# A change to a kernel

A Trainium2 kernel in Tile. Each change is traced through the code before it is run; then its result is given, and at the end why.

## The inputs

From the reference program:

~~~python
D_MODEL = 1024
BATCH = 1
SEQ = 1024
DEPTH = 1
HEAD_DIM = 64
DIL_PAIRS = ((128, 1), (512, 4), (2048, 16))
N_DIL_GROUPS = len(DIL_PAIRS)
HEADS_PER_DIL_GROUP = 4
N_DIL_HEADS = N_DIL_GROUPS * HEADS_PER_DIL_GROUP
DIL_WIDTH = N_DIL_HEADS * HEAD_DIM
DIL_OUT_WIDTH = HEADS_PER_DIL_GROUP * HEAD_DIM
N_FOX_HEADS = 8
FOX_WIDTH = N_FOX_HEADS * HEAD_DIM
FOX_BLOCK = 128
N_BRANCHES = 2
D_FF = -(-8 * D_MODEL // (3 * 256)) * 256
RMS_EPS = 1e-6
NEG_INF = -1e30
ATTN_SCALE = HEAD_DIM ** -0.5
IN_COLS = 3 * DIL_WIDTH + 3 * FOX_WIDTH + N_FOX_HEADS + N_BRANCHES * D_MODEL
kernel_name = 'hybrid_dilated_fox_gated_block'
_drawn_inputs = setup_inputs
def setup_inputs(seed: int = 0) -> dict:
    key = jax.random.key(seed)
    ks = jax.random.split(key, 13)
    f32 = jnp.float32
    def dense(k, shape, fan_in, gain=1.0):
        return jax.random.normal(k, shape, f32) * (gain * fan_in ** -0.5)
    return {
        'x': jax.random.normal(ks[0], (BATCH, SEQ, D_MODEL), f32),
        'norm_mix_g': 1.0 + 0.01 * jax.random.normal(ks[1], (DEPTH, D_MODEL), f32),
        'w_in': dense(ks[2], (DEPTH, D_MODEL, IN_COLS), D_MODEL),
        'b_fgt': jax.random.uniform(ks[3], (DEPTH, N_FOX_HEADS), f32, 1.0, 4.0),
        'b_gate': 0.01 * jax.random.normal(ks[4], (DEPTH, N_BRANCHES * D_MODEL), f32),
        'w_dil_out': dense(ks[5], (DEPTH, DIL_OUT_WIDTH, D_MODEL), DIL_OUT_WIDTH),
        'w_fox_out': dense(ks[6], (DEPTH, FOX_WIDTH, D_MODEL), FOX_WIDTH),
        'w_out': dense(ks[7], (DEPTH, D_MODEL, D_MODEL), D_MODEL),
        'norm_ffn_g': 1.0 + 0.01 * jax.random.normal(ks[8], (DEPTH, D_MODEL), f32),
        'w_ffn_in': dense(ks[9], (DEPTH, D_MODEL, 2 * D_FF), D_MODEL),
        'w_ffn_down': dense(ks[10], (DEPTH, D_FF, D_MODEL), D_FF),
        'norm_final_g': 1.0 + 0.01 * jax.random.normal(ks[11], (D_MODEL,), f32),
    }
def setup_inputs(seed=0):
    import zlib
    import numpy as np
    out = dict(_drawn_inputs(seed))
    spreads = {}
    factors = {'norm_mix_g': 8.0, 'b_gate': 30.178, 'norm_ffn_g': 34.111, 'norm_final_g': 31.996}
    for name, (base, spread) in spreads.items():
        noise = np.random.default_rng([zlib.crc32(name.encode()), seed]).standard_normal(out[name].shape)
        drawn = base * np.exp(spread * noise) if base else spread * noise
        out[name] = __import__('jax').numpy.asarray(drawn.astype(out[name].dtype))
    for name, factor in factors.items():
        out[name] = (out[name] * factor).astype(out[name].dtype)
    return out
~~~

## The kernel

This version passes the check below. Parts that the changes do not touch are left out, as marked.

~~~python
from contextlib import ExitStack
import concourse.bass as bass
import concourse.tile as tile
from concourse import bass_isa, mybir
from concourse.masks import make_identity
from concourse._compat import with_exitstack
F32 = mybir.dt.float32
F32R = mybir.dt.float32r
I32 = mybir.dt.int32
AF = mybir.ActivationFunctionType
ALU = mybir.AluOpType
PSUM = bass.MemoryType.PSUM
P = 128
D = 1024
S = 1024
KT = D // P
NT = S // P
HALF = 512
DH = 64
SCALE = DH ** -0.5
EPS = 1e-6
DIL_W = 768
FOX_W = 512
# ... lines 24 to 26 left out
DFF = 2816
NFF = DFF // P
NEG = -1e30
BIG = 1e33
SLOPES = [2.0 ** (-8.0 * k / 12.0) for k in range(1, 13)]
class Pair:
    def __init__(self, hi, lo):
        self.hi, self.lo = hi, lo
    def __getitem__(self, idx):
        return Pair(self.hi[idx], self.lo[idx])
@with_exitstack
def layer_kernel(
# ... lines 39 to 53 left out
):
# ... lines 55 to 57 left out
    def pool_of(name, bufs, side="left"):
        return tc.tile_pool(name=name, bufs=bufs, side=side, reuse_waits="tile")
    wpool = ctx.enter_context(tc.tile_pool(name="wpool", bufs=2))
    cpool = ctx.enter_context(tc.tile_pool(name="cpool", bufs=1))
    small = ctx.enter_context(tc.tile_pool(name="small", bufs=4))
    right = ctx.enter_context(tc.tile_pool(name="right", bufs=1, side="right")).tile([P, 88], F32, name="right")
    nc.gpsimd.memset(right[:], 0.0)
    h_ctx = pool_of("hpool", 1)
    hpool = h_ctx.__enter__()
    psd = ctx.enter_context(tc.tile_pool(name="psd", bufs=6, space=PSUM))
    psf = ctx.enter_context(tc.tile_pool(name="psf", bufs=2, space=PSUM))
    dpool = ctx.enter_context(tc.tile_pool(name="dpool", bufs=1, space=bass.MemoryType.DRAM))
    o_dram = dpool.tile([6, P, S], F32, name="o_dram")
    uid = [0]
    def nm(s):
        uid[0] += 1
        return f"{s}_{uid[0]}"
    def pd():
        return psd.tile([P, HALF], F32, tag="d", name=nm("pd"))
    def split(hi, lo, src):
        nc.scalar.activation(out=hi, in_=src, func=AF.Copy)
        nc.vector.tensor_tensor(out=lo, in0=src, in1=hi.bitcast(F32), op=ALU.subtract)
    def mm3(psum, w, m, start, stop):
        nc.tensor.matmul(psum, w.hi, m.hi, start=start, stop=False)
        nc.tensor.matmul(psum, w.hi, m.lo, start=False, stop=False)
        last_mm[0] = nc.tensor.matmul(psum, w.lo, m.hi, start=False, stop=stop)
    last_mm = [None]
    last_w = [None]
    def load_w(src, kt, n, tag="w", bufs=2, pool=None, chunk=None, rpool=None, rbufs=2, shared=0, between=None):
        pool = pool or wpool
        row = -(-n // P) * P
        hi = pool.tile([P, kt, row], F32R, tag=tag + "h", name=nm("wh"), bufs=bufs)
        lo = pool.tile([P, kt, row], F32R, tag=tag + "l", name=nm("wl"), bufs=bufs)
        chunk = chunk or n
        for c0 in range(0, n, chunk):
            cs = slice(c0, min(n, c0 + chunk))
            own = rpool and c0 >= shared
            raw = (rpool if own else wpool).tile([P, kt, cs.stop - c0], F32, tag="wr", name=nm("wr"),
                                                 bufs=rbufs if own else 2)
            last_w[0] = nc.sync.dma_start(out=raw[:], in_=src[:, cs].rearrange("(k p) c -> p k c", p=P))
            if between and c0 == chunk:
                between()
            split(hi[:, :, cs], lo[:, :, cs], raw[:])
        return Pair(hi, lo)
    nc.scalar.preload_act_table_set("natural_log_exp_and_others")
    ident = cpool.tile([P, P], F32, name="ident")
    make_identity(nc, ident[:])
    ones = cpool.tile([P, P], F32, name="ones")
    epst = cpool.tile([P, 1], F32, name="epst")
    nc.gpsimd.memset(epst[:], EPS)
    def load_gain(pool, g):
        t = pool.tile([P, D], F32, tag="gain", name=nm("gain"), bufs=1)
        nc.scalar.dma_start(out=t[:], in_=g.broadcast_to([P, D]))
        return t
    def rstd(ss, by_sqrt):
        def tiny(n):
            return small.tile([P, 1], F32, tag=n, name=nm(n))
        y, t, v, r = tiny("y"), tiny("t"), tiny("v"), tiny("r")
        nc.vector.tensor_scalar(out=v[:], in0=ss[:], scalar1=1.0 / D, scalar2=EPS,
                                op0=ALU.mult, op1=ALU.add)
        if by_sqrt:
            nc.scalar.activation(out=t[:], in_=ss[:], func=AF.Sqrt, scale=1.0 / D, bias=epst[:])
# ... lines 120 to 130 left out
    def norm_transpose(xt, gain, hT, col, pool, by_sqrt, bufs=2):
        hn = pool.tile([P, D], F32, tag="hn", name=nm("hn"), bufs=bufs)
        ss = small.tile([P, 1], F32, tag="ss", name=nm("ss"))
# ... lines 134 to 137 left out
        for k0 in range(0, KT, 4):
            pt = psf.tile([P, HALF], F32, tag="f", name=nm("pt"))
# ... lines 140 to 144 left out
    def projT1(w, h2, evac, hh):
        pt = pd()
        for k in range(KT):
            mm3(pt[:], w[:, k], h2[hh][:, k], k == 0, k == KT - 1)
        evac(hh, pt)
    def projT(w, h2, evac, kt=KT):
        pt = [pd(), pd()]
        for k in range(kt):
            for hh in range(2):
                m = h2[hh][:, k]
                nc.tensor.matmul(pt[hh][:], w.hi[:, k], m.hi, start=(k == 0), stop=False)
                nc.tensor.matmul(pt[hh][:], w.hi[:, k], m.lo, start=False, stop=False)
            for hh in range(2):
                m = h2[hh][:, k]
                nc.tensor.matmul(pt[hh][:], w.lo[:, k], m.hi, start=False, stop=(k == kt - 1))
        for hh in range(2):
            evac(hh, pt[hh])
    hT_t = hpool.tile([P, 2, KT, S], F32R, name="hT_t")
    hT_all = Pair(hT_t[:, 0], hT_t[:, 1])
    hT = [hT_all[:, :, hh * HALF:(hh + 1) * HALF] for hh in range(2)]
    g_dram = dpool.tile([2 * KT, P, S], F32, name="g_dram")
    fqk_dram = dpool.tile([2, 4, P, S], F32, name="fqk_dram")
    vf_dram = dpool.tile([NT, P, FOX_W], F32, name="vf_dram")
    dqk_dram = dpool.tile([2, 3, 2, P, S], F32, name="dqk_dram")
    vd_dram = dpool.tile([3, NT, P, 256], F32, name="vd_dram")
    STR = ((1, 4, 8), (1, 8, 8))
    def view(t, r):
        return t.rearrange("p (i r) -> p r i", r=r)
    def ahead(pool, c0, dst, dl=1, sc=1.0):
        pf = [psf.tile([P, HALF], F32, tag="f", name=nm("pf")) for _ in range(2)]
        w = load_w(w_in[:, c0:c0 + P], KT, P)
        for hh in range(2):
            for k in range(KT):
                mm3(pf[hh][:], w[:, k], hT[hh][:, k], k == 0, k == KT - 1)
        n = HALF // dl
        st = pool.tile([P, dl, S // dl], F32, tag="fst", name=nm("fst"), bufs=2)
        for hh in range(2):
            nc.scalar.activation(out=st[:, :, hh * n:(hh + 1) * n], in_=view(pf[hh][:], dl), func=AF.Copy, scale=sc)
        nc.scalar.dma_start(out=dst, in_=st[:].rearrange("p r i -> p (r i)"))
    def dil_cols(u, g, a):
        return a * DIL_W + g * 256 + u * P
    TWOS = [[(0, g, a) for g in range(2)] for a in range(2)]
    BESIDE = [(0, 2, 0), (0, 2, 1)] + [(1, g, a) for g in range(3) for a in range(2)]
    B11, B21 = hT[0][:, :4], hT[0][:, 4:]
    B12, B22 = hT[1][:, :4], hT[1][:, 4:]
    def raw_w(src):
        t = wpool.tile([P, KT, P], F32, tag="wr", name=nm("wr"), bufs=2)
        nc.sync.dma_start(out=t[:], in_=src.rearrange("(k p) c -> p k c", p=P))
        return t
    def pair_of(raw, k=KT, pool=None, tag="w", bufs=2):
        pool = pool or wpool
        w = Pair(pool.tile([P, k, P], F32R, tag=tag + "h", name=nm("wh"), bufs=bufs),
                 pool.tile([P, k, P], F32R, tag=tag + "l", name=nm("wl"), bufs=bufs))
        split(w.hi[:], w.lo[:], raw)
        return w
    def left_side(pool, rg, ru, bufs):
        g1, g2, u1, u2 = rg[:, :4], rg[:, 4:], ru[:, :4], ru[:, 4:]
        A1 = pair_of(rg[:])
        s12 = pool.tile([P, KT, P], F32, tag="s", name=nm("s12"), bufs=2)
        nc.gpsimd.tensor_tensor(out=s12[:, :4], in0=u1, in1=u2, op=ALU.add)
        nc.gpsimd.tensor_tensor(out=s12[:, 4:], in0=s12[:, :4], in1=g1, op=ALU.subtract)
        S12 = pair_of(s12[:], KT, pool, "s12", bufs)
        s34 = pool.tile([P, KT, P], F32, tag="s", name=nm("s34"), bufs=2)
        nc.gpsimd.tensor_tensor(out=s34[:, :4], in0=g1, in1=u1, op=ALU.subtract)
        nc.gpsimd.tensor_tensor(out=s34[:, 4:], in0=g2, in1=s12[:, 4:], op=ALU.subtract)
        S34 = pair_of(s34[:], KT, pool, "s34", 1)
        return A1, S12, S34, pair_of(u2, 4, pool, "a22", 2)
    def prod(bank, a, b, first=False):
        for k in range(4):
            w, m = a[:, k], b[:, k]
            for n, (p, q) in enumerate(((w.hi, m.hi), (w.hi, m.lo), (w.lo, m.hi))):
                last_mm[0] = nc.tensor.matmul(bank[:], p, q, start=first and k == 0 and n == 0,
                                              stop=k == 3 and n == 2, skip_group_check=True)
    def projections(pool, T, c, dst, dls, sc):
        T1, T2, T3, T4 = T
        A1, S12, S34, A22 = left_side(pool, *[raw_w(w_in[:, c0:c0 + P]) for c0 in c], 1)
        b1, b2, b3 = pd(), pd(), pd()
        o1, o2 = [pool.tile([P, dl, S // dl], F32, tag="qo", name=nm("qo"), bufs=3) for dl in dls]
        n1, n2 = [HALF // dl for dl in dls]
        cc, v2, v3 = [pool.tile([P, HALF], F32, tag=n, name=nm(n), bufs=1) for n in ("cc", "v2", "v3")]
        def copy(out, bank, r=1):
            nc.scalar.activation(out=out, in_=view(bank[:], r), func=AF.Copy, scale=sc)
        def join(out, bank, other, r=1):
            p, q = view(bank[:], r), view(other[:], r)
            if sc == 1.0:
                nc.vector.tensor_tensor(out=out, in0=p, in1=q, op=ALU.add)
            else:
                nc.vector.scalar_tensor_tensor(out=out, in0=p, scalar=sc, in1=q, op0=ALU.mult, op1=ALU.add)
        flat = view(cc[:], 1), view(v2[:], 1), view(v3[:], 1)
        prod(b1, A1[:, :4], B11, True)
        copy(flat[0], b1)
        prod(b2, S12[:, 4:], T2, True)
        join(flat[1], b2, cc)
        prod(b1, A1[:, 4:], B21)
        copy(o1[:, :, :n1], b1, dls[0])
        prod(b2, S34[:, :4], T3)
        join(flat[2], b2, cc)
        prod(b3, S12[:, :4], T1, True)
        join(o2[:, :, n2:], b3, v3, dls[1])
        prod(b2, A22, T4)
        join(o2[:, :, :n2], b2, cc, dls[1])
        prod(b3, S34[:, 4:], B22)
        join(o1[:, :, n1:], b3, v2, dls[0])
        for o, d in zip((o2, o1), dst[::-1]):
            nc.gpsimd.dma_start(out=d, in_=o[:].rearrange("p r i -> p (r i)"))
    LAG = 3
# ... lines 251 to 254 left out
    def finish(pool, po, den, o):
        dn = pool.tile([P, HALF], F32, tag="den", name=nm("den"), bufs=1)
        rn = pool.tile([P, HALF], F32, tag="rc", name=nm("rc"), bufs=1)
        nc.scalar.activation(out=rn[:], in_=den[:], func=AF.Ln)
        nc.scalar.activation(out=rn[:], in_=rn[:], func=AF.Exp, scale=-1.0)
        nc.vector.tensor_tensor(out=dn[:], in0=den[:], in1=rn[:], op=ALU.mult)
        nc.vector.scalar_tensor_tensor(out=dn[:], in0=dn[:], scalar=2.0, in1=rn[:],
                                       op0=ALU.subtract, op1=ALU.mult)
        nc.vector.scalar_tensor_tensor(out=o, in0=po[:], scalar=-1.0, in1=dn[:],
                                       op0=ALU.mult, op1=ALU.mult)
    def turns(ops):
        done = []
        for two in zip(*ops[::-1]):
            for o, a, b in two:
                def mm():
                    return nc.tensor.matmul(o, a, b, start=True, stop=True)
                if len(done) < 2:
                    done.append(mm())
                else:
                    with tc.issue_after(done[0].ins), tc.issue_after(done[1].ins):
                        mm()
    lf = cpool.tile([P, NT, 8], F32, name="lf")
    negc = cpool.tile([P, NT, 8], F32, name="negc")
    with pool_of("foxv", 2) as vpool:
        xts = []
        def load_x():
            i = len(xts)
            if i < NT:
                xts.append(vpool.tile([P, D], F32, tag="xt", name=nm("xt"), bufs=4))
                nc.sync.dma_start(out=xts[i][:], in_=x[i * P:(i + 1) * P, :])
# ... lines 285 to 287 left out
        bg = cpool.tile([P, 16], F32, name="bg")
        bf = cpool.tile([P, 8], F32, name="bf")
# ... lines 290 to 295 left out
        def values(i):
            hh, c = divmod(i * P, HALF)
            st = vpool.tile([P, FOX_W], F32, tag="vst", name=nm("vst"), bufs=2)
            n = 256 if i < 2 else FOX_W
            for c0 in range(0, FOX_W, n):
                pv = pd()
                for k in range(KT):
                    mm3(pv[:, :n], hT[hh][:, k, c:c + P], wv[:, k, c0:c0 + n], k == 0, k == KT - 1)
                nc.vector.tensor_copy(st[:, c0:c0 + n], pv[:, :n])
            nc.gpsimd.dma_start(out=vf_dram[i], in_=st[:])
# ... lines 306 to 312 left out
    with pool_of("comb1", 1) as tpool:
        hl = tpool.tile([P, 2, 4, 4, HALF], F32R, name="tT1")
        T1, T2, T3, T4 = T = [Pair(hl[:, 0, i], hl[:, 1, i]) for i in range(4)]
        def form(k0):
            ks = slice(k0, k0 + 2)
            f1, f2, f3, f4 = [wpool.tile([P, 2, HALF], F32, tag=t, name=nm("f"), bufs=2)
                              for t in ("wh", "wh", "wl", "wl")]
            def vec(out, p, q, op=ALU.subtract):
                nc.vector.tensor_tensor(out=out[:], in0=p[:], in1=q[:], op=op)
            def back(out, b):
                vec(out, b.hi[:, ks].bitcast(F32), b.lo[:, ks].bitcast(F32), ALU.add)
            def keep(t, f):
                split(t.hi[:, ks], t.lo[:, ks], f[:])
            back(f3, B11)
            back(f2, B12)
            back(f4, B22)
            vec(f1, f2, f3)
            keep(T1, f1)
            vec(f2, f4, f2)
            keep(T3, f2)
            vec(f4, f4, f1)
            keep(T2, f4)
            back(f3, B21)
            vec(f3, f3, f4)
            keep(T4, f3)
        with pool_of("dilv", 1) as vpool:
            w12 = Pair(*[vpool.tile([P, KT, 512], F32R, name=nm("wv"), bufs=1) for _ in range(2)])
            w0 = Pair(*[vpool.tile([P, KT, 264], F32R, name=nm("wv"), bufs=1) for _ in range(2)])
            for w, cols in ((w0, [(2 * DIL_W, 128, 0), (2 * DIL_W + 128, 128, 128), (FGT0, 8, 256)]),
                            (w12, [(2 * DIL_W + 256 + i * P, P, i * P) for i in range(4)])):
                for c0, n, at in cols:
                    raw = wpool.tile([P, KT, n], F32, tag="wr" if n == P else "wf", name=nm("wr"), bufs=2 if n == P else 1)
                    nc.sync.dma_start(out=raw[:], in_=w_in[:, c0:c0 + n].rearrange("(k p) c -> p k c", p=P))
                    split(w.hi[:, :, at:at + n], w.lo[:, :, at:at + n], raw[:])
            for g0, w, n in ((0, w0, 264), (1, w12, 512)):
                for tt in range(NT):
                    pv = pd()
                    for k in range(KT):
                        st = hT_all[:, k, tt * P:(tt + 1) * P] if g0 == 0 else hT_all[:, k, tt::8]
                        mm3(pv[:, :n], st, w[:, k, :n], k == 0, k == KT - 1)
                    st = vpool.tile([P, 512], F32, tag="vst", name=nm("vst"), bufs=2)
                    m = n // 256 * 256
                    nc.scalar.activation(out=st[:, :m], in_=pv[:, :m], func=AF.Copy)
                    if g0 == 0:
                        nc.vector.tensor_tensor(out=lf[:, tt, :], in0=pv[:, 256:264], in1=bf[:], op=ALU.add)
                        nc.scalar.dma_start(out=vd_dram[0, tt], in_=st[:, :m])
                    else:
                        nc.scalar.dma_start(out=vd_dram[1:3, tt].rearrange("g p c -> p g c"),
                                            in_=st[:].rearrange("p (g c) -> p g c", g=2))
            form(0)
            form(2)
        with pool_of("cums", 1) as cums:
            upper = cums.tile([P, P], F32, name="upper", bufs=1)
            nc.gpsimd.memset(upper[:], 1.0)
            nc.gpsimd.affine_select(out=upper[:], in_=upper[:], compare_op=ALU.is_ge, fill=0.0, base=0,
                                    pattern=[[1, P]], channel_multiplier=-1)
            az = cums.tile([P, NT * 8], F32, name="az", bufs=1)
            u = cums.tile([P, NT * 8], F32, name="u", bufs=1)
            t1 = cums.tile([P, NT * 8], F32, name="t1", bufs=1)
            z = lf[:].rearrange("p a b -> p (a b)")
            nc.vector.tensor_scalar(out=t1[:], in0=z, scalar1=-1.0, scalar2=None, op0=ALU.mult)
            nc.vector.tensor_tensor(out=az[:], in0=z, in1=t1[:], op=ALU.min)
            nc.scalar.activation(out=az[:], in_=az[:], func=AF.Exp)
            nc.vector.tensor_scalar(out=u[:], in0=az[:], scalar1=1.0, scalar2=None, op0=ALU.add)
            nc.vector.tensor_scalar(out=t1[:], in0=u[:], scalar1=-1.0, scalar2=None, op0=ALU.add)
            nc.vector.tensor_tensor(out=az[:], in0=az[:], in1=t1[:], op=ALU.subtract)
            nc.vector.reciprocal(out=t1[:], in_=u[:])
            nc.vector.tensor_tensor(out=az[:], in0=az[:], in1=t1[:], op=ALU.mult)
            nc.scalar.activation(out=u[:], in_=u[:], func=AF.Ln)
            nc.vector.tensor_tensor(out=az[:], in0=az[:], in1=u[:], op=ALU.add)
            nc.vector.scalar_tensor_tensor(out=z, in0=z, scalar=0.0, in1=az[:],
                                           op0=ALU.min, op1=ALU.subtract)
            pc = pd()
            nc.tensor.matmul(pc[:, 0:64], upper[:], z, start=True, stop=True)
            nc.tensor.matmul(pc[:, 64:128], ones[:], z, start=True, stop=True)
            tot = cums.tile([P, NT, 8], F32, name="tot", bufs=1)
            nc.vector.tensor_copy(tot[:], pc[:, 64:128].rearrange("p (a b) -> p a b", a=NT))
            for i in range(1, NT - 1):
                nc.vector.tensor_tensor(out=tot[:, i, :], in0=tot[:, i, :], in1=tot[:, i - 1, :], op=ALU.add)
            nc.vector.tensor_scalar(out=negc[:, 0, :], in0=pc[:, 0:8], scalar1=-1.0, scalar2=None,
                                    op0=ALU.mult)
            nc.vector.scalar_tensor_tensor(out=negc[:, 1:, :],
                                           in0=pc[:, 8:64].rearrange("p (a b) -> p a b", b=8), scalar=-1.0,
                                           in1=tot[:, 0:NT - 1, :], op0=ALU.mult, op1=ALU.subtract)
        with pool_of("proj", 1) as upool:
            for pr in range(0, 4, 2):
                for a in range(2):
                    c0 = FOX0 + a * FOX_W + pr * P
                    projections(upool, T, (c0, c0 + P), [fqk_dram[a, pr + i] for i in range(2)], (1, 1), 1.0)
            for two in TWOS:
                projections(upool, T, [dil_cols(*t) for t in two], [dqk_dram[t] for t in two],
                            [STR[a][g] for u, g, a in two], (SCALE, 1.0)[two[0][2]])
    f_ctx = pool_of("ahead", 1, side="right")
    fpool = f_ctx.__enter__()
    with pool_of("fox", 1) as spool:
        vf = spool.tile([P, NT, 4, 2, DH], F32, name="vf", bufs=1)
        nc.gpsimd.dma_start(out=vf[:].rearrange("p t a b d -> p t (a b d)"), in_=vf_dram.rearrange("t p c -> p t c"))
        def fox_qk(pool, ql, pr):
            qx = [pool.tile([P, S], F32R, tag=f"qx{e}", name=nm("qx"), bufs=1) for e in range(2)]
            kx = [pool.tile([P, S], F32R, tag=f"kx{e}", name=nm("kx"), bufs=1) for e in range(2)]
            for a, xs, sc in ((0, qx, SCALE), (1, kx, 1.0)):
                for e in range(2):
                    raw = pool.tile([P, S], F32, tag="qraw", name=nm("qraw"), bufs=2)
                    for at in half:
                        nc.sync.dma_start(out=raw[at, :], in_=fqk_dram[a, pr, half[e], :])
                    nc.scalar.activation(out=xs[e][:], in_=raw[:], func=AF.Copy, scale=sc)
                    rows = half[e] if a == 0 else half[1 - e]
                    hi = xs[e][rows, :].bitcast(F32)
                    if a == 0:
                        nc.vector.scalar_tensor_tensor(out=ql[e][rows, :], in0=raw[rows, :], scalar=sc, in1=hi,
                                                       op0=ALU.mult, op1=ALU.subtract)
                    else:
                        nc.vector.tensor_tensor(out=xs[e][rows, :], in0=raw[rows, :], in1=hi, op=ALU.subtract)
            return qx, ql, kx
        def fox_scores(pool, qk, h, b):
            qx, ql, kx = qk
            e = h % 2
            nj = 4 * b + 4
            width = [HALF - P * max(0, j - 4 * b) for j in range(nj)]
            off = [sum(width[:j]) for j in range(nj + 1)]
            L = pool.tile([P, off[nj]], F32, tag=f"L{b}", name=nm("L"), bufs=2)
            Mx = pool.tile([P, HALF], F32, tag="Mx", name=nm("Mx"), bufs=4)
            for j in range(nj):
# ... lines 436 to 438 left out
                kj = kx[e][:, j * P:(j + 1) * P]
                nc.tensor.matmul(pt[:, HALF - n:], kj, qx[e][:, qs], start=True, stop=False)
                nc.tensor.matmul(pt[:, HALF - n:], kj, ql[e][:, qs], start=False, stop=True)
                Lj = L[:, off[j]:off[j + 1]]
                c0 = HALF - width[j]
                nc.scalar.activation(out=Lj, in_=pt[:, c0:], func=AF.Identity,
                                     bias=negc[:, j, h:h + 1])
                if j >= 4 * b:
                    nc.gpsimd.affine_select(out=Lj[:, :P], in_=Lj[:, :P], compare_op=ALU.is_ge,
                                            fill=NEG, base=0, pattern=[[1, P]], channel_multiplier=-1)
                if j == 0:
                    if b == 0:
                        nc.vector.tensor_copy(Mx[:, :P], Lj[:, :P])
                else:
                    prev = L[:, c0:HALF] if j == 1 else Mx[:, c0:]
                    nc.vector.tensor_tensor(out=Mx[:, c0:], in0=prev, in1=Lj, op=ALU.max)
            nc.gpsimd.partition_all_reduce(Mx[:], Mx[:], P, bass_isa.ReduceOp.max)
            return L, Mx, width, off
        def fox_exp(sc, b):
# ... lines 458 to 460 left out
            for j0, j1 in runs:
# ... lines 462 to 464 left out
                if n == 1:
                    nc.vector.tensor_tensor(out=Lr, in0=Lr, in1=Mx[:, c0:], op=ALU.subtract)
                else:
                    L3 = Lr.rearrange("p (a c) -> p a c", a=n)
                    nc.vector.tensor_tensor(out=L3, in0=L3,
                                            in1=Mx[:].unsqueeze(1).broadcast_to([P, n, HALF]),
                                            op=ALU.subtract)
                nc.scalar.activation(out=Lr, in_=Lr, func=AF.Exp)
            for j in range(1, nj):
                c0 = HALF - width[j]
                if j == 1 and c0:
                    nc.vector.tensor_copy(Mx[:, :c0], L[:, :c0])
                prev = L[:, c0:HALF] if j == 1 else Mx[:, c0:]
                nc.vector.tensor_tensor(out=Mx[:, c0:], in0=prev, in1=L[:, off[j]:off[j + 1]], op=ALU.add)
        def fox_values(pool, scs, pr, b):
            nj = 4 * b + 4
            for sc in scs:
                fox_exp(sc, b)
            po, den = pd(), pd()
            for j in range(nj - 1, -1, -1):
                for e in (1, 0):
                    L, _, width, off = scs[e]
                    nc.tensor.matmul(po[half[e], HALF - width[j]:], vf[:, j, pr, e], L[:, off[j]:off[j + 1]],
                                     start=(j == nj - 1), stop=(j == 0), skip_group_check=True)
            for e in (1, 0):
                nc.tensor.matmul(den[half[e], :], ones[:, :64], scs[e][1][:], start=True, stop=True)
            o = pool.tile([P, HALF], F32, tag="o", name=nm("o"), bufs=2)
            finish(pool, po, den, o[:])
            nc.gpsimd.dma_start(out=o_dram[2 + pr, :, b * HALF:(b + 1) * HALF], in_=o[:])
        with pool_of("foxa", 2) as apool:
            pend = None
            ql = [apool.tile([P, S], F32R, name=f"ql{e}", bufs=1) for e in range(2)]
            for e in range(2):
                nc.gpsimd.memset(ql[e][half[1 - e], :].bitcast(F32), 0.0)
            for pr in range(4):
                qk = fox_qk(apool, ql, pr)
                for b in range(2):
                    unit = [fox_scores(apool, qk, 2 * pr + e, b) for e in range(2)], pr, b
                    if pend:
                        fox_values(apool, *pend)
                    pend = unit
            fox_values(apool, *pend)
    for u, g, a in BESIDE:
        ahead(fpool, dil_cols(u, g, a), dqk_dram[u, g, a], STR[a][g], (SCALE, 1.0)[a])
    with pool_of("dil", 1) as spool:
        R0 = spool.tile([P, 256], F32, name="R0", bufs=1)
        R1 = spool.tile([P, 2, 256], F32, name="R1", bufs=1)
        R2 = spool.tile([P, P], F32, name="R2", bufs=1)
        with pool_of("dilm", 1) as mpool:
            ri = mpool.tile([P, 256], I32, name="ri", bufs=1)
            nc.gpsimd.iota(out=ri[:], pattern=[[1, 256]], base=0, channel_multiplier=-1)
            nc.vector.tensor_copy(R0[:], ri[:])
            nc.vector.tensor_scalar(out=R2[:], in0=R0[:, :P], scalar1=8.0, scalar2=None, op0=ALU.mult)
            nc.gpsimd.affine_select(out=R0[:], in_=R0[:], compare_op=ALU.is_ge, fill=BIG, base=0,
                                    pattern=[[1, 256]], channel_multiplier=-1)
            nc.gpsimd.affine_select(out=R0[:], in_=R0[:], compare_op=ALU.is_ge, fill=BIG, base=P,
                                    pattern=[[-1, 256]], channel_multiplier=1)
            nc.gpsimd.affine_select(out=R2[:], in_=R2[:], compare_op=ALU.is_ge, fill=BIG, base=0,
                                    pattern=[[1, P]], channel_multiplier=-1)
            odd = mpool.tile([P, P], I32, name="odd", bufs=1)
            oddf = mpool.tile([P, P], F32, name="oddf", bufs=1)
            nc.vector.tensor_scalar(out=odd[:], in0=ri[:, :P], scalar1=1, scalar2=None, op0=ALU.bitwise_and)
            nc.vector.tensor_copy(oddf[:], odd[:])
            nc.vector.scalar_tensor_tensor(out=R2[:], in0=oddf[:], scalar=BIG, in1=R2[:],
                                           op0=ALU.mult, op1=ALU.add)
            r1 = mpool.tile([P, 2, 256], I32, name="r1", bufs=1)
            nc.gpsimd.iota(out=r1[:], pattern=[[-1, 2], [1, 256]], base=0, channel_multiplier=-2)
            nc.vector.tensor_copy(R1[:], r1[:])
            nc.gpsimd.affine_select(out=R1[:], in_=R1[:], compare_op=ALU.is_ge, fill=BIG, base=0,
                                    pattern=[[-1, 2], [1, 256]], channel_multiplier=-2)
            nc.gpsimd.affine_select(out=R1[:], in_=R1[:], compare_op=ALU.is_ge, fill=BIG, base=P,
                                    pattern=[[1, 2], [-1, 256]], channel_multiplier=2)
        vd = spool.tile([P, 3, NT, 2, 2, DH], F32, name="vd", bufs=1)
        for g in range(3):
            nc.gpsimd.dma_start(out=vd[:, g].rearrange("p t a b d -> p t (a b d)"),
                                in_=vd_dram[g].rearrange("t p c -> p t c"))
        def dil_qk(pool, u):
            qk = [[None, None] for _ in range(3)]
            for g in range(3):
                for a in range(2):
                    qk[g][a] = pool.tile([P, STR[a][g], S // STR[a][g]], F32, tag=f"qk{g}{a}", name=nm("dqk"), bufs=1)
                    nc.sync.dma_start(out=qk[g][a][:].rearrange("p r i -> p (r i)"), in_=dqk_dram[u, g, a])
            return qk
        def dil_scores(pool, qk, u, b):
            L0, L1, L2, Mx = [[pool.tile([P] + d, F32, tag=n, name=nm(n), bufs=bufs) for e in range(2)]
                              for n, d, bufs in (("L0", [NT, P], 3), ("L1", [2, 2, 256], 3),
                                                 ("L2", [4, P], 3), ("Mx", [HALF], 4))]
            def rows(g, a, e):
                return qk[g][a][half[e]]
            for jj in range(2):
                pts = [pd(), pd()]
                ms = [P if j < NT - 1 else 64 for j in range(4 * jj, 4 * jj + 4)]
                turns([[(pts[e][:, i * P:i * P + m], rows(0, 1, e)[:, 0, j * P:(j + 1) * P],
                         rows(0, 0, e)[:, 0, j * P + b:j * P + 2 * m:2])
                        for i, (j, m) in enumerate(zip(range(4 * jj, NT), ms))] for e in range(2)])
                for e in range(2):
                    for a, m, w in ((0, 4, P),) if jj == 0 else ((0, 3, P), (3, 1, 64)):
                        nc.vector.scalar_tensor_tensor(
                            out=L0[e][:, 4 * jj + a:4 * jj + a + m, :w], scalar=-SLOPES[2 * u + e],
                            in0=R0[:, b:2 * w:2].unsqueeze(1).broadcast_to([P, m, w]),
                            in1=pts[e][:, a * P:a * P + m * w].rearrange("p (a c) -> p a c", a=m),
                            op0=ALU.mult, op1=ALU.add)
            pts = [pd(), pd()]
            turns([[(pts[e][:, i * P:(i + 1) * P], rows(2, 1, e)[:, b + 2 * i], rows(2, 0, e)[:, b + 2 * i])
                    for i in range(4)] for e in range(2)])
            for e in range(2):
                nc.vector.scalar_tensor_tensor(
                    out=L2[e][:], in0=R2[:].unsqueeze(1).broadcast_to([P, 4, P]), scalar=-SLOPES[8 + 2 * u + e],
                    in1=pts[e][:].rearrange("p (a c) -> p a c", a=4), op0=ALU.mult, op1=ALU.add)
            for r2 in range(2):
                r = b + 2 * r2
                pts = [pd(), pd()]
                turns([[(pts[e][:, kb * 256:kb * 256 + 256], rows(1, 1, e)[:, r + 4 * kb], rows(1, 0, e)[:, r])
                        for kb in range(2)] for e in range(2)])
                for e in range(2):
                    nc.vector.scalar_tensor_tensor(
                        out=L1[e][:, r2], in0=R1[:], scalar=-4.0 * SLOPES[4 + 2 * u + e],
                        in1=pts[e][:].rearrange("p (k i) -> p k i", k=2), op0=ALU.mult, op1=ALU.add)
            scs = list(zip(L0, L1, L2, Mx))
            for sc in scs:
                over_keys(sc, ALU.max)
                nc.gpsimd.partition_all_reduce(sc[3][:], sc[3][:], P, bass_isa.ReduceOp.max)
            return scs
        def by_query(Mx):
            return (Mx[:].rearrange("p (a c) -> p a c", a=NT), Mx[:].rearrange("p (i r) -> p r i", r=2),
                    Mx[:].rearrange("p (m c) -> p c m", c=4))
        def over_keys(sc, op):
            L0, L1, L2, Mx = sc
            M0, M1, M2 = by_query(Mx)
            nc.vector.tensor_copy(M0[:, 0], L0[:, 0, :64])
            nc.vector.tensor_tensor(out=M0[:, 1:], in0=L0[:, 1:, :64], in1=L0[:, :NT - 1, 64:], op=op)
            nc.vector.tensor_tensor(out=M2, in0=M2, in1=L2[:], op=op)
            for kb in range(2):
                nc.vector.tensor_tensor(out=M1, in0=M1, in1=L1[:, :, kb], op=op)
        def dil_exp(sc):
            L0, L1, L2, Mx = sc
            M0, M1, M2 = by_query(Mx)
            nc.vector.tensor_tensor(out=L0[:, :, :64], in0=L0[:, :, :64], in1=M0, op=ALU.subtract)
            nc.vector.tensor_tensor(out=L0[:, :NT - 1, 64:], in0=L0[:, :NT - 1, 64:], in1=M0[:, 1:],
                                    op=ALU.subtract)
            nc.scalar.activation(out=L0[:, :NT - 1], in_=L0[:, :NT - 1], func=AF.Exp)
            nc.scalar.activation(out=L0[:, NT - 1, :64], in_=L0[:, NT - 1, :64], func=AF.Exp)
            nc.vector.tensor_tensor(out=L2[:], in0=L2[:], in1=M2, op=ALU.subtract)
            nc.scalar.activation(out=L2[:], in_=L2[:], func=AF.Exp)
            for kb in range(2):
                nc.vector.tensor_tensor(out=L1[:, :, kb], in0=L1[:, :, kb], in1=M1, op=ALU.subtract)
            nc.scalar.activation(out=L1[:], in_=L1[:], func=AF.Exp)
            over_keys(sc, ALU.add)
        def dil_values(pool, scs, u, b, o):
            for sc in scs:
                dil_exp(sc)
            po, den = pd(), pd()
            todo = []
            for e in (1, 0):
                L0, L1, L2, _ = scs[e]
                p0, p1, p2 = po[half[e], :], *[po[half[e], :].rearrange(*v, **n) for *v, n in (
                    ("p (i r) -> p r i", dict(r=2)), ("p (m c) -> p c m", dict(c=4)))]
                one = [(p1[:, r2], 1, b + 2 * r2 + 4 * kb, L1[:, r2, kb]) for r2 in range(2) for kb in range(2)]
                one += [(p2[:, c2], 2, b + 2 * c2, L2[:, c2]) for c2 in range(4)]
                for j in range(NT):
                    m = P if j < NT - 1 else 64
                    one.append((p0[:, j * 64:j * 64 + m], 0, j, L0[:, j, :m]))
                todo.append(one)
            n = len(todo[0])
            for i in range(n):
                for e, one in zip((1, 0), todo):
                    dst, g, tt, src = one[i]
                    nc.tensor.matmul(dst, vd[:, g, tt, u, e], src, start=(i == 0), stop=(i == n - 1),
                                     skip_group_check=True)
            for e in (1, 0):
                nc.tensor.matmul(den[half[e], :], ones[:, :64], scs[e][3][:], start=True, stop=True)
            finish(pool, po, den, o[:, b::2])
            if b == 1:
                nc.gpsimd.dma_start(out=o_dram[u], in_=o[:])
        with pool_of("dila", 1) as apool:
            pend = None
            for u in range(2):
                qk = dil_qk(apool, u)
                o = apool.tile([P, S], F32, tag="o", name=nm("o"), bufs=1)
                for b in range(2):
                    unit = dil_scores(apool, qk, u, b), u, b, o
                    if pend:
                        dil_values(apool, *pend)
                    pend = unit
            dil_values(apool, *pend)
    for br, dt in merge_order:
        n = br * KT + dt
        ahead(fpool, GATE0 + n * P, g_dram[n])
    f_ctx.__exit__(None, None, None)
    with pool_of("gates", 2) as mpool:
        def land():
            return mpool.tile([P, S], F32, tag="land", name=nm("land"), bufs=4)
        ohl = {}
        def load_o(br, c0, n):
            o = Pair(mpool.tile([P, n, S], F32R, name=nm("oh"), bufs=1),
                     mpool.tile([P, n, S], F32R, name=nm("ol"), bufs=1))
            for c in range(n):
                raw = land()
                nc.gpsimd.dma_start(out=raw[:], in_=o_dram[c0 + c])
                split(o.hi[:, c], o.lo[:, c], raw[:])
            ohl[br] = o
        def merge(br, dt):
# ... lines 667 to 670 left out
            if br == 1:
                ms[dt] = mpool.tile([P, S], F32, tag="m", name=nm("m"), bufs=LAG + 2)
            def evac(hh, pt):
                hs = slice(hh * HALF, (hh + 1) * HALF)
                m, g = ms[dt][:, hs], gt[:, hs]
                if br == 1:
                    nc.vector.tensor_tensor(out=m, in0=pt[:], in1=g, op=ALU.mult)
                else:
                    nc.vector.tensor_tensor(out=g, in0=pt[:], in1=g, op=ALU.mult)
                    nc.vector.tensor_tensor(out=m, in0=m, in1=g, op=ALU.add)
                    split(hT[hh].hi[:, dt], hT[hh].lo[:, dt], m)
            wsrc, kt = ((w_dil_out, 2), (w_fox_out, 4))[br]
            w = load_w(wsrc[:, dt * P:(dt + 1) * P], kt, P)
# ... lines 684 to 690 left out
    x1_dram = dpool.tile([NT, P, D], F32, name="x1_dram")
    x_ctx = pool_of("xpool", 1, side="right")
    x1 = x_ctx.__enter__().tile([P, NT, D], F32, name="x1")
# ... lines 694 to 699 left out
                def mms(t, k):
                    mm3(pts[t][:], hT[hh][:, k, t * P:(t + 1) * P], ws[k // 2][:, k % 2], k == 0, k == KT - 1)
                def take(t):
                    xs = x1[:, 4 * hh + t, c0:c0 + HALF]
                    nc.vector.tensor_tensor(out=xs, in0=pts[t][:], in1=xs, op=ALU.add)
                    if c0 > 0:
                        nc.scalar.dma_start(out=x1_dram[4 * hh + t], in_=x1[:, 4 * hh + t, :])
                        norm_transpose(x1[:, 4 * hh + t, :], gain2, hT[hh], t * P, mpool, True, 4)
# ... lines 708 to 727 left out
    a_dram = dpool.tile([NFF, P, S], F32, name="a_dram")
    t_ctx = pool_of("comb", 1)
    tT = t_ctx.__enter__().tile([P, 2, 3, 4, HALF], F32R, name="tT")
    T2, T3, T4 = [Pair(tT[:, 0, i], tT[:, 1, i]) for i in range(3)]
    T1 = B12
    def from_bank(out, bank, other, op=ALU.add):
        nc.vector.tensor_tensor(out=out, in0=bank[:], in1=other[:], op=op)
    PLAIN = 2
    k_ctx = pool_of("keep", 1, side="right")
    f1 = k_ctx.__enter__().tile([P, 4, HALF], F32, name="f1")
    with pool_of("first", 2) as fpool:
        def plain(j):
            sg = [fpool.tile([P, HALF], F32, tag="sg", name=nm("sg")) for _ in range(2)]
            a = fpool.tile([P, S], F32, tag="a", name=nm("a"))
            def evac_g(hh, pt):
                nc.scalar.activation(out=sg[hh][:], in_=pt[:], func=AF.Sigmoid)
                nc.vector.tensor_tensor(out=sg[hh][:], in0=pt[:], in1=sg[hh][:], op=ALU.mult)
            def evac_u(hh, pt):
                nc.vector.tensor_tensor(out=a[:, hh * HALF:(hh + 1) * HALF], in0=pt[:], in1=sg[hh][:],
                                        op=ALU.mult)
# ... lines 748 to 756 left out
        f2, f3, f4 = [fpool.tile([P, 4, HALF], F32, name=nm("f"), bufs=1) for _ in range(3)]
        def vec(out, p, q, op=ALU.subtract):
            nc.vector.tensor_tensor(out=out[:], in0=p[:], in1=q[:], op=op)
        def back(out, b):
            vec(out, b.hi.bitcast(F32), b.lo.bitcast(F32), ALU.add)
# ... lines 762 to 776 left out
    with pool_of("up", 1) as fpool:
        def tmp(n):
            return fpool.tile([P, HALF], F32, tag=n, name=nm(n), bufs=1)
        def up(j):
            A1, S12, S34, A22 = left_side(fpool, *[raw_w(w_ffn_in[:, c:c + P]) for c in (j * P, DFF + j * P)], 2)
            b1, b2, b3 = pd(), pd(), pd()
            a = fpool.tile([P, S], F32, tag="a", name=nm("a"), bufs=2)
# ... lines 784 to 810 left out
    groups, at = [], 0
# ... lines 812 to 814 left out
    with pool_of("down", 1) as fpool:
        acc = fpool.tile([P, NT, D], F32, name="acc", bufs=1)
        for gi, grp in enumerate(groups):
# ... lines 818 to 826 left out
            for t in range(NT):
                sq = [None, None]
                if last:
                    xf = fpool.tile([P, D], F32, tag="xf", name=nm("xf"), bufs=3)
                if gi == 3:
                    xr = fpool.tile([P, D], F32, tag="xf", name=nm("xr"), bufs=3)
                    nc.gpsimd.dma_start(out=xr[:], in_=x1_dram[t])
                for ch in range(2):
# ... lines 835 to 843 left out
                    if last:
                        sq[ch] = small.tile([P, 1], F32, tag="sq", name=nm("sq"))
# ... lines 846 to 849 left out
                if last:
                    ss = small.tile([P, 1], F32, tag="ss", name=nm("ss"))
# ... lines 852 to 862 left out
_INS = ['x', 'norm_mix_g', 'w_in', 'b_fgt', 'b_gate', 'w_dil_out', 'w_fox_out', 'w_out',
        'norm_ffn_g', 'w_ffn_in', 'w_ffn_down', 'norm_final_g']
_OUTS = [((1, 1024, 1024), 'float32')]
def kernel(**inputs):
# ... lines 867 to 873 left out
    for name in _INS:
        a = _np.ascontiguousarray(inputs[name])
        arrays[f"in_{name}_dram"] = a
        args.append(nc.dram_tensor(f"in_{name}_dram", a.shape, _mybir.dt.from_np(a.dtype), kind="ExternalInput").ap())
    for i, (shape, dtype) in enumerate(_OUTS):
        dt = _mybir.dt.from_np(_np.dtype(dtype))
        args.append(nc.dram_tensor(f"out_{i}_dram", shape, dt, kind="ExternalOutput").ap())
# ... lines 881 to 886 left out
~~~

## The check

Each version is built for the chip and then run in the instruction-level simulator with its race detector on. The run must end, and the outputs must be finite and agree with the reference within bounds. A version can fail by a data race, a semaphore race, a deadlock, NaN or inf, wrong values, a read of memory that it has not written, or a refusal by the build. The simulator fills memory that was never written with NaN and refuses most reads of bytes that still belong to an earlier tile. Tile gives a tile its slot at its first write; tiles of one tag take their slots in the order in which the code first writes them, while other ready work may be reordered; a deadlock over slots is found when the kernel is built.

## Change 1, to the kernel above

~~~diff
--- before.py
+++ after.py
@@ -76,7 +76,7 @@
         return psd.tile([P, HALF], F32, tag="d", name=nm("pd"))
     def split(hi, lo, src):
         nc.scalar.activation(out=hi, in_=src, func=AF.Copy)
-        nc.vector.tensor_tensor(out=lo, in0=src, in1=hi.bitcast(F32), op=ALU.subtract)
+        return nc.vector.tensor_tensor(out=lo, in0=src, in1=hi.bitcast(F32), op=ALU.subtract)
     def mm3(psum, w, m, start, stop):
         nc.tensor.matmul(psum, w.hi, m.hi, start=start, stop=False)
         nc.tensor.matmul(psum, w.hi, m.lo, start=False, stop=False)
@@ -343,7 +343,7 @@
                 for c0, n, at in cols:
                     raw = wpool.tile([P, KT, n], F32, tag="wr" if n == P else "wf", name=nm("wr"), bufs=2 if n == P else 1)
                     nc.sync.dma_start(out=raw[:], in_=w_in[:, c0:c0 + n].rearrange("(k p) c -> p k c", p=P))
-                    split(w.hi[:, :, at:at + n], w.lo[:, :, at:at + n], raw[:])
+                    last = split(w.hi[:, :, at:at + n], w.lo[:, :, at:at + n], raw[:])
             for g0, w, n in ((0, w0, 264), (1, w12, 512)):
                 for tt in range(NT):
                     pv = pd()
@@ -359,9 +359,10 @@
                     else:
                         nc.scalar.dma_start(out=vd_dram[1:3, tt].rearrange("g p c -> p g c"),
                                             in_=st[:].rearrange("p (g c) -> p g c", g=2))
-            form(0)
-            form(2)
-        with pool_of("cums", 1) as cums:
+            if True:
+                form(0)
+                form(2)
+        def decay(cums):
             upper = cums.tile([P, P], F32, name="upper", bufs=1)
             nc.gpsimd.memset(upper[:], 1.0)
             nc.gpsimd.affine_select(out=upper[:], in_=upper[:], compare_op=ALU.is_ge, fill=0.0, base=0,
@@ -399,11 +400,40 @@
                 for a in range(2):
                     c0 = FOX0 + a * FOX_W + pr * P
                     projections(upool, T, (c0, c0 + P), [fqk_dram[a, pr + i] for i in range(2)], (1, 1), 1.0)
+                if pr == 0:
+                    decay(upool)
             for two in TWOS:
                 projections(upool, T, [dil_cols(*t) for t in two], [dqk_dram[t] for t in two],
                             [STR[a][g] for u, g, a in two], (SCALE, 1.0)[two[0][2]])
-    f_ctx = pool_of("ahead", 1, side="right")
+    f_ctx = pool_of("beside", 1)
     fpool = f_ctx.__enter__()
+    R0 = fpool.tile([P, 256], F32, name="R0", bufs=1)
+    R1 = fpool.tile([P, 2, 256], F32, name="R1", bufs=1)
+    R2 = fpool.tile([P, P], F32, name="R2", bufs=1)
+    with pool_of("dilm", 1) as mpool:
+        ri = mpool.tile([P, 256], I32, name="ri", bufs=1)
+        nc.gpsimd.iota(out=ri[:], pattern=[[1, 256]], base=0, channel_multiplier=-1)
+        nc.vector.tensor_copy(R0[:], ri[:])
+        nc.vector.tensor_scalar(out=R2[:], in0=R0[:, :P], scalar1=8.0, scalar2=None, op0=ALU.mult)
+        nc.gpsimd.affine_select(out=R0[:], in_=R0[:], compare_op=ALU.is_ge, fill=BIG, base=0,
+                                pattern=[[1, 256]], channel_multiplier=-1)
+        nc.gpsimd.affine_select(out=R0[:], in_=R0[:], compare_op=ALU.is_ge, fill=BIG, base=P,
+                                pattern=[[-1, 256]], channel_multiplier=1)
+        nc.gpsimd.affine_select(out=R2[:], in_=R2[:], compare_op=ALU.is_ge, fill=BIG, base=0,
+                                pattern=[[1, P]], channel_multiplier=-1)
+        odd = mpool.tile([P, P], I32, name="odd", bufs=1)
+        oddf = mpool.tile([P, P], F32, name="oddf", bufs=1)
+        nc.vector.tensor_scalar(out=odd[:], in0=ri[:, :P], scalar1=1, scalar2=None, op0=ALU.bitwise_and)
+        nc.vector.tensor_copy(oddf[:], odd[:])
+        nc.vector.scalar_tensor_tensor(out=R2[:], in0=oddf[:], scalar=BIG, in1=R2[:],
+                                       op0=ALU.mult, op1=ALU.add)
+        r1 = mpool.tile([P, 2, 256], I32, name="r1", bufs=1)
+        nc.gpsimd.iota(out=r1[:], pattern=[[-1, 2], [1, 256]], base=0, channel_multiplier=-2)
+        nc.vector.tensor_copy(R1[:], r1[:])
+        nc.gpsimd.affine_select(out=R1[:], in_=R1[:], compare_op=ALU.is_ge, fill=BIG, base=0,
+                                pattern=[[-1, 2], [1, 256]], channel_multiplier=-2)
+        nc.gpsimd.affine_select(out=R1[:], in_=R1[:], compare_op=ALU.is_ge, fill=BIG, base=P,
+                                pattern=[[1, 2], [-1, 256]], channel_multiplier=2)
     with pool_of("fox", 1) as spool:
         vf = spool.tile([P, NT, 4, 2, DH], F32, name="vf", bufs=1)
         nc.gpsimd.dma_start(out=vf[:].rearrange("p t a b d -> p t (a b d)"), in_=vf_dram.rearrange("t p c -> p t c"))
@@ -507,37 +537,13 @@
     for u, g, a in BESIDE:
         ahead(fpool, dil_cols(u, g, a), dqk_dram[u, g, a], STR[a][g], (SCALE, 1.0)[a])
     with pool_of("dil", 1) as spool:
-        R0 = spool.tile([P, 256], F32, name="R0", bufs=1)
-        R1 = spool.tile([P, 2, 256], F32, name="R1", bufs=1)
-        R2 = spool.tile([P, P], F32, name="R2", bufs=1)
-        with pool_of("dilm", 1) as mpool:
-            ri = mpool.tile([P, 256], I32, name="ri", bufs=1)
-            nc.gpsimd.iota(out=ri[:], pattern=[[1, 256]], base=0, channel_multiplier=-1)
-            nc.vector.tensor_copy(R0[:], ri[:])
-            nc.vector.tensor_scalar(out=R2[:], in0=R0[:, :P], scalar1=8.0, scalar2=None, op0=ALU.mult)
-            nc.gpsimd.affine_select(out=R0[:], in_=R0[:], compare_op=ALU.is_ge, fill=BIG, base=0,
-                                    pattern=[[1, 256]], channel_multiplier=-1)
-            nc.gpsimd.affine_select(out=R0[:], in_=R0[:], compare_op=ALU.is_ge, fill=BIG, base=P,
-                                    pattern=[[-1, 256]], channel_multiplier=1)
-            nc.gpsimd.affine_select(out=R2[:], in_=R2[:], compare_op=ALU.is_ge, fill=BIG, base=0,
-                                    pattern=[[1, P]], channel_multiplier=-1)
-            odd = mpool.tile([P, P], I32, name="odd", bufs=1)
-            oddf = mpool.tile([P, P], F32, name="oddf", bufs=1)
-            nc.vector.tensor_scalar(out=odd[:], in0=ri[:, :P], scalar1=1, scalar2=None, op0=ALU.bitwise_and)
-            nc.vector.tensor_copy(oddf[:], odd[:])
-            nc.vector.scalar_tensor_tensor(out=R2[:], in0=oddf[:], scalar=BIG, in1=R2[:],
-                                           op0=ALU.mult, op1=ALU.add)
-            r1 = mpool.tile([P, 2, 256], I32, name="r1", bufs=1)
-            nc.gpsimd.iota(out=r1[:], pattern=[[-1, 2], [1, 256]], base=0, channel_multiplier=-2)
-            nc.vector.tensor_copy(R1[:], r1[:])
-            nc.gpsimd.affine_select(out=R1[:], in_=R1[:], compare_op=ALU.is_ge, fill=BIG, base=0,
-                                    pattern=[[-1, 2], [1, 256]], channel_multiplier=-2)
-            nc.gpsimd.affine_select(out=R1[:], in_=R1[:], compare_op=ALU.is_ge, fill=BIG, base=P,
-                                    pattern=[[1, 2], [-1, 256]], channel_multiplier=2)
-        vd = spool.tile([P, 3, NT, 2, 2, DH], F32, name="vd", bufs=1)
-        for g in range(3):
-            nc.gpsimd.dma_start(out=vd[:, g].rearrange("p t a b d -> p t (a b d)"),
+        vd = [None, None, None]
+        def load_vd(pool, g):
+            vd[g] = pool.tile([P, NT, 2, 2, DH], F32, name="vd", bufs=1)
+            nc.gpsimd.dma_start(out=vd[g][:].rearrange("p t a b d -> p t (a b d)"),
                                 in_=vd_dram[g].rearrange("t p c -> p t c"))
+        load_vd(spool, 0)
+        load_vd(spool, 1)
         def dil_qk(pool, u):
             qk = [[None, None] for _ in range(3)]
             for g in range(3):
@@ -546,9 +552,9 @@
                     nc.sync.dma_start(out=qk[g][a][:].rearrange("p r i -> p (r i)"), in_=dqk_dram[u, g, a])
             return qk
         def dil_scores(pool, qk, u, b):
-            L0, L1, L2, Mx = [[pool.tile([P] + d, F32, tag=n, name=nm(n), bufs=bufs) for e in range(2)]
-                              for n, d, bufs in (("L0", [NT, P], 3), ("L1", [2, 2, 256], 3),
-                                                 ("L2", [4, P], 3), ("Mx", [HALF], 4))]
+            L0, L2, Mx, L1 = [[pool.tile([P] + d, F32, tag=n, name=nm(n), bufs=bufs) for e in range(2)]
+                              for n, d, bufs in (("L0", [NT, P], 3), ("L2", [4, P], 3),
+                                                 ("Mx", [HALF], 4), ("L1", [2, 2, 256], 3))]
             def rows(g, a, e):
                 return qk[g][a][half[e]]
             for jj in range(2):
@@ -629,7 +635,7 @@
             for i in range(n):
                 for e, one in zip((1, 0), todo):
                     dst, g, tt, src = one[i]
-                    nc.tensor.matmul(dst, vd[:, g, tt, u, e], src, start=(i == 0), stop=(i == n - 1),
+                    nc.tensor.matmul(dst, vd[g][:, tt, u, e], src, start=(i == 0), stop=(i == n - 1),
                                      skip_group_check=True)
             for e in (1, 0):
                 nc.tensor.matmul(den[half[e], :], ones[:, :64], scs[e][3][:], start=True, stop=True)
@@ -640,9 +646,13 @@
             pend = None
             for u in range(2):
                 qk = dil_qk(apool, u)
-                o = apool.tile([P, S], F32, tag="o", name=nm("o"), bufs=1)
                 for b in range(2):
-                    unit = dil_scores(apool, qk, u, b), u, b, o
+                    scs = dil_scores(apool, qk, u, b)
+                    if b == 0:
+                        o = apool.tile([P, S], F32, tag="o", name=nm("o"), bufs=1)
+                    if not pend:
+                        load_vd(apool, 2)
+                    unit = scs, u, b, o
                     if pend:
                         dil_values(apool, *pend)
                     pend = unit
~~~

### Trace

1. Diff inventory.
- `split` returns its subtract instruction, and `last = split(...)` binds it. No buffer changes.
- `form(0)` and `form(2)` go under `if True:`.
- The `cums` pool block becomes `decay(cums)`, called as `decay(upool)` after `pr == 0`. Names `upper`, `az`, `u`, `t1`, `tot` now live in pool "proj", and `pc` still comes from `pd()`.
- Pool "ahead" (right side) becomes "beside" (left). R0, R1, R2 and the "dilm" scratch are built there, before "fox".
- `vd`, one tile `[P, 3, NT, 2, 2, DH]`, becomes a list of three `[P, NT, 2, 2, DH]` tiles made by `load_vd`: g = 0 and 1 in `spool`, g = 2 in `apool`.
- `dil_scores` creates L0, L2, Mx, L1 in that order.
- The matmul operand becomes `vd[g][:, tt, u, e]`.
- `o` is created after the scores, when `b == 0`.

2. `split` and `last`. Does returning the instruction alter anything? Callers elsewhere ignore the value, and nothing printed reads `last`. `if True:` keeps `form` inside the "dilv" block. Closed.

3. `decay(upool)`: who writes its inputs? `lf` is written by `nc.vector.tensor_tensor(out=lf[:, tt, :], in0=pv[:, 256:264], ...)` for all eight `tt`, earlier in program order. `negc` is first read in `fox_scores` as bias, after the call. The call runs once, at pr = 0 of (0, 2). Dependencies through `lf` and `negc` stay tracked by tile.

4. Do the new names collide in "proj"? Its tags are s, s12h/l, s34h/l, a22h/l, qo, cc, v2, v3. None is `u`, `az`, `t1`, `upper` or `tot`. No collision.

5. PSUM for `pc`. It takes a "d" slot after two calls of `projections`, whose b1, b2, b3 end in evacuations that do not need `pc`. Its two `start=True` matmuls write columns 0:64 and 64:128 of one bank. The second clears written-bits, not data, as the Trainium skill's PSUM page states, and neither group accumulates further. Values survive.

6. Space in "proj", in bytes. s 8192, s12 8192, s34 8192, a22 8192, qo 12288, cc/v2/v3 6144: 51200. `decay` adds 512 + 4·256 = 1536, giving 52736. The sibling "dilv" at the same stack level holds w12 32768, w0 2·8·264·4 = 33792/2 per half, so first doubtful.

7. Correction of step 6: w0 is two tiles of 8·264·4 = 8448, that is 16896; w12 is two of 16384, 32768; vst is 2·2048 = 4096. Sum 53760. "dilv" already needs more than the 52736 of "proj" over the same base, so the addition fits.

8. Pool order for "beside". On the left the stack is wpool, cpool, small, hpool, beside, then fox (closed), dil (closed), and `f_ctx.__exit__` before "gates". "dilm" opens and closes inside beside before fox. Last in, first out holds. "comb1" has closed before it opens.

9. Space in fox. vf 16384, qx/kx 16384, qraw 8192, ql 8192, L0 2·5120 = 10240, L1 2·13312 = 26624, Mx 8192, o 4096, den and rc 4096: 102400. beside holds fst 8192 and R0/R1/R2 3584, 11776. hpool is 65536 and wpool 24832. The printed cpool, small and right tiles come to about 2784. Total about 207328 against about 208 KiB usable by the SBUF page. It fits on the printed lines; parts of `fox_scores` and `fox_exp` are left out, but they are unchanged.

10. R0, R1, R2. The moved block has the same operations and operands: iota and affine_select on GpSimd in SBUF, copies on Vector. They are written before `dil_scores` reads them, and beside outlives "dil". Closed.

11. `dil_scores` order. The left side `L0, L2, Mx, L1` matches the tuple order of shapes and bufs. `scs = list(zip(L0, L1, L2, Mx))` remains in the old order, so `over_keys` unpacks correctly. First writes are unchanged, so slot order per tag is unchanged.

12. `o`. At u = 1, b = 0 the new `o` is bound after the scores, while `pend` still carries the old object in its tuple. The old `o` is stored by `if b == 1: nc.gpsimd.dma_start(out=o_dram[u], in_=o[:])` before the new one's first write in `finish`. One slot suffices.

13. `load_vd`: which slots do the three tiles get? The line is `vd[g] = pool.tile([P, NT, 2, 2, DH], F32, name="vd", bufs=1)`. There is no `tag=`, and neither the name nor the assigned variable carries g. Tiles of equal default tag share `bufs` slots. Is the default taken from the name? The kernel itself bears on this: w12's two halves are made by one expression with `name=nm("wv"), bufs=1` and no tag, and both are live together in every `mm3`. `ql` does it with `name=f"ql{e}", bufs=1`. Those need distinct names to get distinct slots. Here both `spool` calls use plain "vd". Whether the default follows the name or the variable, g = 0 and g = 1 fall on one tag with one slot of 8·2·2·64·4 = 8192 bytes.

14. Running it. `load_vd(spool, 0)`: the DMA writes vd[0], which takes the only slot. `load_vd(spool, 1)`: the DMA is vd[1]'s first write and needs that slot, so it needs vd[0] released. Release depends on all accessors of vd[0]. Those are the matmuls with g = 0 in each of the four `dil_values` calls, the last at u = 1, b = 1.

15. Can those readers run first? In `dil_values`, `one` begins with four p1 entries of g = 1, then four of g = 2, then eight of g = 0: n = 16. At i = 0 the matmul reads `vd[1][:, b, u, e]` with start=True. The g = 0 matmuls are i = 8 to 15 of the same `po` accumulation and come after it. Even if scheduling moved some of one unit, `finish` of that unit needs the whole group. So vd[1]'s load waits for vd[0]'s last reader, which waits for matmuls that read vd[1]. The cycle has no exit on any schedule.

16. vd[2] in `apool`. It is a different pool, so its "vd" slot is separate. It is loaded after the first scores and before the first `dil_values`. No fault.

17. Indexing. `vd[g][:, tt, u, e]` is `[P, 64]`, the same shape as before, with tt at most 7. Legal stationary operand in SBUF.

18. Weighing. Every moved block closes on its lines. The split of `vd` leaves two simultaneously needed tiles on one slot, a cycle over slots certain on every schedule and met when the kernel is built. The forecast is a deadlock, with the remaining doubt on how the builder derives the default tag.

Verdict before the run: it deadlocks (chance of passing: 6 in 100).

### Result

The version deadlocked.

~~~text
DeadlockException: Deadlock detected!
Tile vd_3777 (needed by I-3778, InstDMACopy from kernel.py::543) is waiting for a slot of tag 'vd' (without tag= or offset=, a tile's tag is its name) of pool 'dil' (bufs=1); all of that tag's slots are held by vd_3775.
Tile L0_552_3872 (needed by I-3890, InstTensorScalarPtr from kernel.py::568) is waiting for a slot of tag 'L0' of pool 'dila' (bufs=3); all of that tag's slots are held by L0_532_3794, L0_533_3795, L0_551_3871.
Tile L2_554_3874 (needed by I-3916, InstTensorScalarPtr from kernel.py::577) is waiting for a slot of tag 'L2' of pool 'dila' (bufs=3); all of that tag's slots are held by L2_534_3796, L2_535_3797, L2_553_3873.
Tile L1_558_3878 (needed by I-3924, InstTensorScalarPtr from kernel.py::586) is waiting for a slot of tag 'L1' of pool 'dila' (bufs=3); all of that tag's slots are held by L1_538_3800, L1_539_3801, L1_557_3877.
Tile wh_750_5466 (needed by I-5470, InstActivation from kernel.py::78) is waiting for a slot of tag 'wh' of pool 'wpool' (bufs=2); all of that tag's slots are held by wh_732_5380, wh_743_5428.
Tile wr_765_5543 (needed by I-5544, InstDMACopy from kernel.py::97) is waiting for a slot of tag 'wr' of pool 'wpool' (bufs=2); all of that tag's slots are held by wr_752_5468, wr_759_5506.
If the tiles on a line above must be live at the same time, raise bufs= for their tag or give some of them another tag.
  line 891, in kernel: with _tile.TileContext(nc, schedule_with_timeline_sim=True) as tc:
~~~

## Trying a fix

Steps 13 to 15 found it: vd_3777 waits for tag 'vd' of pool 'dil' (bufs=1), held by vd_3775, the g = 0 tile. The L0, L2, L1, wh and wr lines queue behind it. Each g needs its own name; bufs=2 would also serve, but would double the slots in 'dila'.

~~~diff
--- before.py
+++ after.py
@@ -540,5 +540,5 @@
         vd = [None, None, None]
         def load_vd(pool, g):
-            vd[g] = pool.tile([P, NT, 2, 2, DH], F32, name="vd", bufs=1)
+            vd[g] = pool.tile([P, NT, 2, 2, DH], F32, name=f"vd{g}", bufs=1)
             nc.gpsimd.dma_start(out=vd[g][:].rearrange("p t a b d -> p t (a b d)"),
                                 in_=vd_dram[g].rearrange("t p c -> p t c"))
~~~

Names vd0, vd1 and vd2 give three tags with one slot each, so no load waits for another value tile. Pool "dil" grows by 8192 bytes: vd0 and vd1 take 16384, and "dila" about 79872 on the printed lines, 96256 together, below the 102400 of the fox stage on the same base. L0, L1 and L2 keep their counts. The remaining risk is a fault hidden by the deadlock, in the moved pools or in left-out lines. Chance of passing: 91 in 100.

The patched version passed the check.

The run confirms that the slot cycle is gone and that no second fault lay behind it in the check; the patched version was not run on a chip. The patch cures the fault, adds no order and gives up no part of the change. "Each g needs its own name" is too wide: only g = 0 and g = 1 share a pool. That the wh and wr lines "queue behind it" is likely, but the message does not link them.

## Why change 1 failed

A tile made without `tag=` or `offset=` takes its name as its tag, as the message states, and tiles of one tag in one pool share its `bufs` slots. Two tiles that must be live together therefore need two tags or two slots. In the kernel before the change a single `vd` tile in pool "dil" held all three groups, so one slot was enough.

On a chip. The build stops while the instructions are being ordered, so no program exists and nothing reaches a chip.

The trace in hindsight. The forecast before the first run was right, and steps 13 to 15 decided it. Step 2 is false where it says "nothing printed reads `last`": the "down" loop prints `if last:` several times. What binds the name there is left out, and it plays no part in this failure. The 16896 bytes that step 6 gives to each half of w0 are the total of both; step 7 corrects this, and its total and that of step 9 recount correctly on the printed lines. Step 13 left open whether the default tag follows the name or the variable; the message settles it as the name, and the patched version, which changes only the name, passed.

To carry over. When one tile is split into several made by a helper, check that each tile live together gets its own tag or enough `bufs`. A constant `name=` without `tag=` or `offset=` puts those of one pool on one tag.
